# A change to a kernel

A Trainium2 kernel in raw Bass. Each change is traced through the code before it is run; then its result is given, and at the end why.

## The inputs

From the reference program:

~~~python
D_MODEL = 1024
BATCH = 1
SEQ = 256
DEPTH = 1
D_MIX = D_MODEL
C_CONV = D_MIX // 4
C_POOL = D_MIX // 4
C_ATTN = D_MIX - C_CONV - C_POOL
DIFF_HEADS = 4
DIFF_HEAD_DIM = C_ATTN // (2 * DIFF_HEADS)
CONV_WIDTH = 31
POOL_WINDOWS = (2, 4, 8, 16)
POOL_GROUP = C_POOL // len(POOL_WINDOWS)
N_IN = 2 * C_CONV + C_POOL + 3 * C_ATTN
N_EXPERT_GROUPS = 4
EXPERTS_PER_GROUP = 4
N_EXPERTS = N_EXPERT_GROUPS * EXPERTS_PER_GROUP
D_EXPERT = D_MODEL // 4
MOE_TOP_K = 2
ATTN_BLOCK = 128
NORM_EPS = 1e-6
DEPTH_2 = 2
HEAD_DIM = 64
A_Q_HEADS = 8
A_KV_HEADS = 2
WINDOW = 128
B_HEADS = 8
WIN_ROWS = 8
WIN_COLS = 16
QCOLS = 16
KCOLS = QCOLS + WIN_COLS
C_Q_HEADS = 8
C_KV_HEADS = 2
A_Q = A_Q_HEADS * HEAD_DIM
A_KV = A_KV_HEADS * HEAD_DIM
B_W = B_HEADS * HEAD_DIM
C_Q = C_Q_HEADS * HEAD_DIM
C_KV = C_KV_HEADS * HEAD_DIM
BRANCH_WIDTH = A_Q
N_BRANCH = 3
IN_SIZES = (A_Q, A_KV, A_KV, B_W, B_W, B_W, C_Q, C_KV, C_KV, N_BRANCH * D_MODEL)
D_FF = 2816
META = 16
BLOCK = 128
def setup_inputs(seed=0):
    out = dict(first_inputs(seed))
    for name, value in second_inputs(seed + 1).items():
        if name != "x":
            out[name + "_2"] = value
    return out
def setup_inputs(seed=0):
    import zlib
    import numpy as np
    out = dict(_drawn_inputs(seed))
    spreads = {}
    factors = {'conv_b': 3.695,
     'conv_ln_g': 4.726,
     'conv_ln_b': 7.047,
     'conv_pw_b': 3.74,
     'pool_scale': 3.844,
     'q_norm_g': 4.844,
     'k_norm_g': 4.341,
     'router_g_b': 8.0,
     'router_e_b': 8.0,
     'ffn1_norm_2': 6.122,
     'mix_norm_2': 8.0,
     'sink_a_2': 8.0,
     'rpb_b_2': 6.469,
     'qnorm_c_2': 8.0,
     'knorm_c_2': 8.0,
     'ffn2_norm_2': 6.295,
     'final_norm_2': 2.726}
    for name, (base, spread) in spreads.items():
        noise = np.random.default_rng([zlib.crc32(name.encode()), seed]).standard_normal(out[name].shape)
        drawn = base * np.exp(spread * noise) if base else spread * noise
        out[name] = __import__('jax').numpy.asarray(drawn.astype(out[name].dtype))
    for name, factor in factors.items():
        out[name] = (out[name] * factor).astype(out[name].dtype)
    return out
~~~

## The kernel

This version passes the check below. Parts that the changes do not touch are left out, as marked.

~~~python
from contextlib import ExitStack
import numpy as np
import concourse.bass as bass
from concourse import mybir
F32 = mybir.dt.float32
F32R = mybir.dt.float32r
I32 = mybir.dt.int32
ALU = mybir.AluOpType
ACT = mybir.ActivationFunctionType
AX = mybir.AxisListType
P = 128
D = 1024
KD = D // P
SEQ = 256
META = 16
L = SEQ + META
EPS = 1e-6
LAYERS = 2
HD = 64
FF = 2816
FT = FF // P
HEADS1 = 4
MOE_T = 4096 // P
MOE_HALF = MOE_T // 2
# ... lines 25 to 27 left out
RING = 4
AHEAD = 3
IN1, OUT1 = 18, 8
# ... lines 31 to 59 left out
IN1_AT = {e: c for c, e in enumerate(IN1_ORDER)}
KEYS_A, KEYS_B = (4, 5, 0, 1), (2, 3, 6, 7)
# ... lines 62 to 68 stand in the diff
PAIRS = 12
ST = L
# ... lines 71 to 77 left out
C_QN = C_G + 9 * KD
# ... lines 79 to 81 left out
C_PS = C_PWB + 2
C_QN1 = C_PS + 2
# ... lines 84 to 90 stand in the diff
M_SEL4 = M_SEL16 + 9 * 17
M_TAB = M_SEL4 + 16
M_MA = M_TAB + 4 * L
NM = M_MA + 3 * L
class Count:
    def __init__(self, start=0):
        self.n, self.term, self.stack = start, 0, []
    def up(self, k=1):
        self.n += k
        return k
    @property
    def now(self):
        return self.term + self.n
    def enter(self, i, per, first=0):
# ... lines 105 to 107 left out
    def leave(self, turns):
        n0, term, per, first = self.stack.pop()
        assert self.n - (n0 - first * per) == per, (self.n - (n0 - first * per), per)
        self.term, self.n = term, n0 + per * turns
def build(nc, stream, xT, cols, mats, b1mats, rpbz, u_rows, out):
    with ExitStack() as ctx:
        def sb(name, shape, dt=F32):
            return ctx.enter_context(nc.sbuf_tensor(name, shape, dt))
        def sem(name):
            return ctx.enter_context(nc.semaphore(name))
# ... lines 118 to 123 left out
        a_hi = sb("a_hi", [P, FT, L], F32R)
        a_lo = sb("a_lo", [P, FT, L], F32R)
        qk = sb("qk", [P, 18, L])
        G = sb("G", [P, GATE_T, L])
        v_tok = sb("v_tok", [P, 3, 6 * P])
        S_all = sb("S_all", [P, 8 * ST])
# ... lines 130 to 132 left out
        rstd = sb("rstd", [P, L])
        col = sb("col", [P, NC])
        mat = sb("mat", [P, NM])
        small = sb("small", [P, 256])
        router_w = sb("router_w", [P, KD, 20])
        PS = ctx.enter_context(nc.psum_tensor("PS", [P, 8, 512], F32))
        ident, ones = mat[:, M_ID:M_ID + P], mat[:, M_ONES:M_ONES + P]
        Gf = G[:, :, :].rearrange("p a b -> p (a b)")
        vstage = [G[:, 6, :], G[:, 7, :]]
        acc, sq, ms = G[:, 20, :], G[:, 21, :], G[:, 22, :]
        half_acc, half_sq = G[:, 18, :], G[:, 19, :]
        zero = small[:, 1:2]
# ... lines 145 to 148 left out
        Y = Gf[:, 5440:5952].rearrange("p (i t) -> p i t", i=2)
        YC = Gf[:, 5952:6464].rearrange("p (i t) -> p i t", i=2)
        qk_f = qk[:, :, :].rearrange("p a b -> p (a b)")
# ... lines 152 to 158 stand in the diff
        Sm = G[:, 21, :]
        PT_b = [PT[:, 0:512], PT[:, 512:1024]]
# ... lines 161 to 168 left out
        S_f = S_all[:, :]
# ... lines 170 to 176 left out
        head_sq = S_f[:, 0:4 * SEQ].rearrange("p (j t) -> p j t", j=4)
        o_tok = [S_f[:, 1536 + SEQ * i:1536 + SEQ * (i + 1)] for i in range(2)]
        eps_ms, lam_sum, lam_e, lam = small[:, 96:98], small[:, 98:100], small[:, 100:102], small[:, 102:103]
        head_ms, head_rs = small[:, 104:120], small[:, 120:136]
        root0, root1 = small[:, 136:152], small[:, 152:168]
# ... lines 182 to 187 stand in the diff
        chunk_used = sem("chunk_used")
        out_free = sem("out_free")
        aux_out, aux_free = sem("aux_out"), sem("aux_free")
        inputs_landed, consts_landed = sem("inputs_landed"), sem("consts_landed")
        x_hi_done, x_lo_done = sem("x_hi_done"), sem("x_lo_done")
        squares_summed, rstd_done = sem("squares_summed"), sem("rstd_done")
# ... lines 194 to 227 left out
            sem("alibi_landed"), sem("conv_w_landed"), sem("pool_consts_landed"), sem("tables_landed"))
        router_w_ready = sem("router_w_ready")
# ... lines 230 to 237 stand in the diff
        def bank(o):
            return (o + 2) % 4
# ... lines 240 to 249 left out
        def down_done(m, kt=FT):
            return (kt * (m + 1) - 1) // BLK
# ... lines 252 to 262 left out
        def pair_hi(act, l, p):
            act.wait_ge(pv_out, l * PAIRS + p + 1)
            act.activation(a_hi[:, p, 0:SEQ], PS[:, 7, 0:SEQ], ACT.Copy).then_inc(o_hi_done, 1)
        def m_out(a, m):
            return a[:, 4 * m:4 * m + 4, SEQ:L], PS[:, 6, 0:64].rearrange("p (t i) -> p t i", t=4)
        def m_hi(act, l, m):
            act.wait_ge(m_pv_out, l * 3 + m + 1)
            to, of = m_out(a_hi, m)
            act.activation(to, of, ACT.Copy).then_inc(m_hi_done, 1)
        def sig(act, ob, l, k, nt):
# ... lines 273 to 280 stand in the diff
        def b1c(hd, c, n=1):
            c += 76 if hd % 2 else 48
            return small[:, c:c + n]
        def pair_lo(dve, l, p):
            dve.wait_ge(o_hi_done, l * PAIRS + p + 1)
            dve.tensor_tensor(a_lo[:, p, 0:SEQ], PS[:, 7, 0:SEQ], a_hi[:, p, 0:SEQ].bitcast(F32),
                              ALU.subtract).then_inc(o_lo_done, 1)
# ... lines 288 to 339 left out
        def _(act):
            def split_hi(n, slot):
                if isinstance(n, int):
                    act.wait_ge(raw_landed[slot], 16 * (n // RING + 1))
                    if n >= RING:
                        act.wait_ge(chunk_used, n - RING + 1)
                else:
                    act.wait_ge(raw_landed[slot], 4 * n + (16 - 4 * slot))
                    act.wait_ge(chunk_used, n - (RING - 1))
                act.activation(w_hi[:, slot, :], raw[:, slot, :], ACT.Copy).then_inc(hi_done, 1)
            def norm_hi(v, m, o, n_tok=L):
                act.wait_ge(out_free, o + 1)
                act.activation(x_hi[:, m, 0:n_tok], h[:, m, 0:n_tok], ACT.Copy,
                               scale=col[:, bass.ds(C_G + v * KD + m, 1)]).then_inc(x_hi_done, 1)
            ff = Count()
            def ffn_up(c0, slot0, o, tiles, n_tok, one_split=False):
                def finish(b, f, k):
                    act.wait_ge(a_ready, ff.now + k)
                    act.activation(a_hi[:, bass.ds(f, 1), 0:n_tok], S_sb[:, b, 2:3, 0:n_tok], ACT.Copy)\
# ... lines 359 to 365 stand in the diff
                        if s == 2:
                            finish(0, f, 1)
                        if s % 2 == 1:
                            act.wait_ge(out_free, o + s)
                            act.activation(S_sb[:, s // 2, 0, 0:n_tok], S_sb[:, s // 2, 0, 0:n_tok], ACT.Silu).then_inc(act_done, 1)
                    ff.up(2)
                turn(c0, o, 0, True)
                with act.Fori(1, tiles // 2) as i:
                    ff.enter(i, 2, 1)
# ... lines 375 to 386 stand in the diff
                act.activation(x_hi[:, m, :], h[:, m, :], ACT.Copy,
                               scale=col[:, C_G + m:C_G + m + 1]).then_inc(x_hi_done, 1)
            for n in range(1, AHEAD):
                split_hi(n, n)
            def head_tile(c):
# ... lines 392 to 394 left out
                act.activation(qk[:, t, 0:SEQ], PS[:, c % 2, 0:SEQ], ACT.Copy).then_inc(qk_raw, 1)
# ... lines 396 to 408 left out
            def probs1_out(hd):
                act.wait_ge(turned1_done, hd + 1)
                for m in range(2):
                    at = 6 * P * (hd % 2) + 3 * P * m
# ... lines 413 to 428 left out
            def conv_out():
                e = "conv"
                act.wait_ge(misc_out, MISC_AT[e] + 1)
                for i in range(2):
                    ins = act.activation(Y[:, i, :], PS[:, misc_bank(e), i * SEQ:(i + 1) * SEQ], ACT.Identity,
# ... lines 434 to 442 left out
            def conv_silu():
                act.wait_ge(misc_free[misc_bank("conv_spread") % 2], misc_uses("conv_spread"))
                for i in range(2):
                    act.activation(Y[:, i, :], YC[:, i, :], ACT.Silu, scale=col[:, C_LNG + i:C_LNG + i + 1],
                                   bias=col[:, C_LNB + i:C_LNB + i + 1]).then_inc(conv_act, 1)
            def conv_mix_hi():
                act.wait_ge(misc_out, MISC_AT["pointwise"] + 1)
                for i in range(2):
                    act.activation(a_hi[:, i, 0:SEQ], PS[:, misc_bank("pointwise"), i * SEQ:(i + 1) * SEQ], ACT.Identity,
                                   bias=col[:, C_PWB + i:C_PWB + i + 1]).then_inc(conv_hi, 1)
            def pool_mix_hi():
                act.wait_ge(pool_out, 1)
# ... lines 455 to 460 stand in the diff
                if c == 6:
                    act.wait_ge(lam_exp, 1)
                    act.activation(lam_e, lam_sum, ACT.Exp).then_inc(lam_exp, 1)
# ... lines 464 to 502 left out
                if c < IN1 + OUT1 - 4:
                    split_hi(c + AHEAD, (c + AHEAD) % RING)
# ... lines 505 to 521 stand in the diff
                nt, units = tokens(l), meta_units(l)
                cb = l * LAYER_C + B1_CHUNKS
                ob = l * LAYER_O + B1_OUTS
                sl, bk = B2S, 0
                ffn_up(cb, sl, ob, FT, L)
# ... lines 527 to 631 left out
        def _(pe):
            ax = Count()
            def aux_begin():
                k = ax.n
                if not (isinstance(ax.now, int) and k < 4):
                    pe.wait_ge(aux_free, ax.now - 3)
                return 4 + k % 4
            def aux_end(mm):
                mm.then_inc(aux_out, ax.up())
# ... lines 641 to 645 left out
            def pe_out1(n, b, m, kt, first, last):
                slot = n % RING
                hi, lo = w_hi[:, slot, b * P:(b + 1) * P], w_lo[:, slot, b * P:(b + 1) * P]
                to, xh, xl = out1_acc(m), a_hi[:, kt, 0:SEQ], a_lo[:, kt, 0:SEQ]
# ... lines 650 to 661 stand in the diff
                mm.then_inc(chunk_used, 1)
            def stat(v):
# ... lines 664 to 674 stand in the diff
                            beside(s)
                turn(cb, ob, True)
                with pe.Fori(1, tiles // 2) as i:
                    turn(cb + i * 4, ob + i * 4, False)
            def down(cb, slot0, ob, bk0, kt, n_tok, abase, beside=None):
                blk = 0
                for m in range(KD):
                    for k in range(kt):
                        c, b = blk // BLK, blk % BLK
                        if b == 0:
                            pe.wait_ge(lo_done, cb + (c + 1))
                        if k == 0:
                            pe.wait_ge(out_free, ob + (m - 3))
                        if m == 0:
                            pe.wait_ge(a_lo_done, abase + (k + 1))
                        mm = product(PS[:, (bk0 + m) % 4, 0:n_tok], (slot0 + c) % RING, b,
                                     a_hi[:, k, 0:n_tok], a_lo[:, k, 0:n_tok], k == 0, k == kt - 1)
                        if b == BLK - 1:
                            mm.then_inc(chunk_used, 1)
                        blk += 1
                    if beside is not None:
                        beside(m)
# ... lines 697 to 901 left out
            for i in range(2):
                pe.wait_ge(in_free[i], IN1 // 2)
                pe.wait_ge(misc_free[i], len(MISC) // 2)
            for x, kt in enumerate(KEYS_A):
# ... lines 906 to 910 left out
                mm.then_inc(chunk_used, 1)
# ... lines 912 to 918 stand in the diff
                pe.wait_ge(lo_done, n + 1)
# ... lines 920 to 922 left out
                for m, x in order:
# ... lines 924 to 927 left out
                    if x == 3:
                        if m == 0:
                            mm.then_inc(out1_even, 1)
                        else:
# ... lines 932 to 956 stand in the diff
            def gates_cast(half):
# ... lines 958 to 971 stand in the diff
                ob += 2 * MOE_HALF + KD
                ab += MOE_HALF
            assert ax.n == B1_AUX, (ax.n, B1_AUX)
            castC_at = B1_AUX + CASTC_IN_LAYER
            for l in range(LAYERS):
# ... lines 977 to 979 left out
                sl, bk = B2S, B2B
# ... lines 981 to 1163 left out
        def _(dve):
            st = Count()
            ax = Count()
            def step(ins):
                ins.then_inc(dve_step, st.up())
                dve.wait_ge(dve_step, st.now)
            def split_lo(n, slot):
                dve.wait_ge(hi_done, n + 1)
                dve.tensor_tensor(w_lo[:, slot, :], raw[:, slot, :], w_hi[:, slot, :].bitcast(F32),
                                  ALU.subtract).then_inc(lo_done, 1)
            def norm_lo(v, m, n_tok=L):
                dve.wait_ge(x_hi_done, v * KD + (m + 1))
                dve.scalar_tensor_tensor(x_lo[:, m, 0:n_tok], h[:, m, 0:n_tok], col[:, bass.ds(C_G + v * KD + m, 1)],
                                         x_hi[:, m, 0:n_tok].bitcast(F32), ALU.mult, ALU.subtract).then_inc(x_lo_done, 1)
            def aux_bank():
                dve.wait_ge(aux_out, ax.now + 1)
                return 4 + ax.n % 4
            def inverse_root(x, y, done, k, t0=None, t1=None):
                n, r = x.shape[1], x.shape[0]
                if t0 is None:
                    t0, t1 = G[0:r, 21, 0:n], G[0:r, 23, 0:n]
                    dve.wait_ge(aux_free, ax.now)
                step(dve.tensor_scalar(t0.bitcast(I32), x.bitcast(I32), 1, None, ALU.logical_shift_right))
                step(dve.tensor_scalar(y.bitcast(I32), t0.bitcast(I32), -1.0, float(0x5F3759DF), ALU.mult, ALU.add))
                for i in range(3):
                    step(dve.tensor_tensor(t0, y, y, ALU.mult))
                    step(dve.scalar_tensor_tensor(t1, t0, -0.5, x, ALU.mult, ALU.mult))
                    ins = dve.scalar_tensor_tensor(y, t1, 1.5, y, ALU.add, ALU.mult)
                    if i < 2 or done is None:
                        step(ins)
                    else:
                        ins.then_inc(done, k)
            def mean_square(v):
                b = aux_bank()
                dve.tensor_scalar(ms, PS[:, b, 0:L], 1.0 / D, EPS, ALU.mult, ALU.add).then_inc(aux_free, ax.up())
                inverse_root(ms, rstd[:, :], rstd_done, 1)
                dve.wait_ge(rstd_done, v + 1)
            def residual(v, m, o, bk, coef, n_tok):
                dve.scalar_tensor_tensor(h[:, m, 0:n_tok], PS[:, bk, 0:n_tok], coef, h[:, m, 0:n_tok],
                                         ALU.mult, ALU.add).then_inc(out_free, 1)
                if v is not None:
# ... lines 1205 to 1211 stand in the diff
                                      a_hi[:, bass.ds(f, 1), 0:n_tok].bitcast(F32), ALU.subtract).then_inc(a_lo_done, 1)
# ... lines 1213 to 1219 stand in the diff
                        if s == 2:
                            finish(0, f, 1)
                        if first and s == 0 and v is not None:
                            mean_square(v)
                        b = s // 2
# ... lines 1225 to 1231 stand in the diff
                        if experts is None:
                            dve.tensor_tensor(S_sb[:, b, 1, 0:n_tok], ps, scale, ALU.mult).then_inc(out_free, 1)
                        else:
                            dve.tensor_tensor(up, PS[:, (bk0 + s) % 4:(bk0 + s) % 4 + 1, 0:n_tok], scale, ALU.mult).then_inc(out_free, 1)
                        dve.wait_ge(out_free, o + (s + 1))
                        dve.wait_ge(act_done, ff.now + (b + 1))
# ... lines 1238 to 1246 left out
            def down(cb, slot0, ob, bk0, kt, coef, v, n_tok, beside=None):
                for c in range(kt * KD // BLK):
                    split_lo(cb + (c + AHEAD), (slot0 + c + AHEAD) % RING)
                    for m in range(KD):
                        if down_done(m, kt) == c:
                            dve.wait_ge(chunk_used, cb + (c + 1))
                            residual(v, m, ob + m, (bk0 + m) % 4, coef, n_tok)
                            if beside is not None:
                                beside(m)
# ... lines 1256 to 1287 left out
                misc_read("stat", dve.tensor_scalar(eps_ms.unsqueeze(2), PS[:, b, L:L + 4].rearrange("p (u x) -> p u x", u=2)[:, :, 0:1],
                                                    EPS / D, EPS * EPS, ALU.mult, ALU.add))
# ... lines 1290 to 1395 left out
            def out1_tile(m):
                if m % 2 == 0:
                    dve.wait_ge(out1_even, m // 2 + 1)
                else:
                    dve.wait_ge(chunk_used, IN1 + 4 + m // 2 + 1)
                dve.scalar_tensor_tensor(h[:, m, 0:SEQ], out1_acc(m), 1.0, h[:, m, 0:SEQ], ALU.mult, ALU.add).then_inc(out_free, 1)
                dve.wait_ge(out_free, m + 1)
            for c in range(IN1 + OUT1):
# ... lines 1404 to 1464 left out
                if c < IN1 + OUT1 - 4:
                    split_lo(c + AHEAD, (c + AHEAD) % RING)
# ... lines 1467 to 1541 stand in the diff
                ob += 2 * MOE_HALF + KD
            assert ax.n == B1_AUX
            dve.memset(biasB[:, :, :, SEQ:L], 0.0).then_inc(setup_done, 1)
            dve.wait_ge(tables_landed, 16)
            for l in range(LAYERS):
# ... lines 1547 to 1549 left out
                sl, bk = B2S, B2B
# ... lines 1551 to 1720 left out
        def _(pool):
            st = Count()
            def step(ins):
                ins.then_inc(pool_step, st.up())
                pool.wait_ge(pool_step, st.now)
            def sum_squares(o, n=KD):
                for m in range(n):
                    if o is not None:
                        pool.wait_ge(out_free, o + (m + 1))
                    if m == 0:
                        step(pool.tensor_tensor(acc, h[:, 0, :], h[:, 0, :], ALU.mult))
                        continue
                    step(pool.tensor_tensor(sq, h[:, m, :], h[:, m, :], ALU.mult))
                    ins = pool.tensor_tensor(acc, acc, sq, ALU.add)
                    if m < n - 1:
                        step(ins)
                    else:
                        ins.then_inc(squares_summed, 1)
# ... lines 1739 to 1752 left out
            for t in range(2):
# ... lines 1754 to 1756 left out
                for g in range(2 * t + 2):
                    nxt, r0 = (UW, UQ)[g % 2], 2 * w - 1
                    p0 = 64 if g == 2 * t + 1 else 0
                    step(pool.tensor_tensor(nxt[p0:P, t, r0:L], last[p0:P, t, r0:L], last[p0:P, t, r0 - w:L - w], ALU.add))
                    if g >= 2 * t:
                        step(pool.tensor_tensor(pooled_in[p0:p0 + 64, t, :], nxt[p0:p0 + 64, t, 16:L],
# ... lines 1763 to 1769 stand in the diff
                nt, units = tokens(l), meta_units(l)
                ob = l * LAYER_O + B1_OUTS
                sum_squares(ob + FFN_UP)
                SWAPS = [(k, e) for k, e in enumerate(QKV_EVENT_LIST) if e[0] in ("swapA", "swapC")]
                for n, (k, (what, i)) in enumerate(SWAPS):
                    tab = M_TAB + (0 if what == "swapA" else 2 * L)
                    pool.wait_ge(aux_free, l * LAYER_A + (B1_AUX + 1 + k + 1))
# ... lines 1777 to 1869 left out
def kernel(**inputs):
# ... lines 1871 to 1875 left out
    at = 0
# ... lines 1877 to 1889 left out
    for kt in KEYS_A:
        put(w[:, kt])
    put(w[:, KEYS_B, :, :].reshape(-1, P, P))
    for half in range(2):
# ... lines 1894 to 1906 left out
        qa, ka, va, qb, kb, vb, qc, kc, vc, gates = np.split(w, np.cumsum([512, 128, 128, 512, 512, 512, 512, 128, 128]), axis=1)
# ... lines 1908 to 1910 left out
        put(np.stack([tiles(x) for x in wb], 1).reshape(-1, P, P))
# ... lines 1912 to 1915 left out
    col = np.zeros((P, NC), f)
# ... lines 1917 to 1924 left out
    for l in range(LAYERS):
        col[:, C_QN + 2 * l] = np.tile(a["qnorm_c_2"][l], 2)
        col[:, C_QN + 2 * l + 1] = np.tile(a["knorm_c_2"][l], 2)
        col[:, C_SINK + 9 * l:C_SINK + 9 * l + 8] = a["sink_a_2"][l][None, :]
        col[:, C_SINK + 9 * l + 8] = np.repeat(a["sink_a_2"][l], META)
    for at_, name in ((C_CONVB, "conv_b"), (C_LNG, "conv_ln_g"), (C_LNB, "conv_ln_b"), (C_PWB, "conv_pw_b"), (C_PS, "pool_scale")):
        col[:, at_:at_ + 2] = by_tile(a[name][0])
    col[:, C_QN1] = np.tile(a["q_norm_g"][0], 2)
    col[:, C_QN1 + 1] = np.tile(a["k_norm_g"][0], 2)
# ... lines 1934 to 1940 stand in the diff
    b1[:, :2560] = block1_constants()
# ... lines 1942 to 1962 left out
    u_rows = nc.dram_tensor("u_rows", (2, P, UW_T), F32, kind="Internal").ap()
# ... lines 1964 to 1966 left out
~~~

## The check

Each version is built for the chip and then run in the instruction-level simulator with its race detector on. The run must end, and the outputs must be finite and agree with the reference within bounds. A version can fail by a data race, a semaphore race, a deadlock, NaN or inf, wrong values, a read of memory that it has not written, or a refusal by the build. The simulator fills memory that was never written with NaN and refuses most reads of bytes that still belong to an earlier tile.

## Change 1, to the kernel above

~~~diff
--- before.py
+++ after.py
@@ -62,7 +62,7 @@
 MISC = ["stat", "sum0", "spread0", "spread1", "v0", "conv", "conv_mean", "conv_var", "sum1", "conv_spread",
         "spread2", "spread3", "v1", "pointwise"]
 MISC_AT = {e: i for i, e in enumerate(MISC)}
-B1_EVENTS = [("stat", 1), ("router", 0), ("router_turn", 0), ("gates_turn", 0)] + [("gates_cast", e) for e in range(8)]
+B1_EVENTS = [("router", 0), ("gates_turn", 0)] + [("gates_cast", e) for e in range(8)]
 B1E = {e: i for i, e in enumerate(B1_EVENTS)}
 B1_AUX = len(B1_EVENTS)
 TAPS, TAP_T, UW_T = 8, 284, 288
@@ -84,7 +84,9 @@
 C_SUB = C_QN1 + 2
 C_LAM = C_SUB + 1
 C_RB = C_LAM + 4
-C_RW = C_RB + 1
+C_FIRST = C_RB + 20
+C_SEL = C_FIRST + 4
+C_RW = C_SEL + 16
 NC = C_RW + KD * 20
 M_ID, M_ONES, M_PA, M_PC = 0, P, 2 * P, 3 * P
 M_SEL16 = 4 * P
@@ -152,7 +154,8 @@
         v_stage = qk[:, 8:10, 0:SEQ]
         UP, UQ, pooled_in = qk[:, 10:12, :], qk[:, 12:14, :], qk[:, 14:16, 0:SEQ]
         o_part, square_out = qk[:, 16, 0:SEQ], qk[:, 17, 0:SEQ]
-        gates_T = qk[0:16, 16, 0:SEQ]
+        gates_T = a_hi[0:48, 20, 0:SEQ]
+        gate_sel = a_lo[0:48, 20, 0:16]
         PTf = PT[:, 0:816]
         S_sb = S_all[:, 0:6 * L].rearrange("p (b n t) -> p b n t", b=2, n=3)
         S4 = S_all[:, 0:8 * ST].rearrange("p (u b q t) -> p u b q t", u=2, b=2, q=2)
@@ -182,6 +185,9 @@
         o_ssq, o_rs = small[:, 168:176], small[:, 176:184]
         conv_ms, conv_rs = small[:, 184:186], small[:, 186:188]
         qk_gain = small[:, 188:190]
+        squares = qk[:, 0:KD, 0:SEQ]
+        def router_cols(at, n):
+            return S_f[:, 1664 + at:1664 + at + n]
         gates_bc = Gf[:, 0:16 * SEQ].rearrange("p (e t) -> p e t", e=16)
         raw_landed = [sem(f"raw_landed{s}") for s in range(RING)]
         hi_done, lo_done = sem("hi_done"), sem("lo_done")
@@ -230,8 +236,9 @@
         dve_step, act_step, pool_step = sem("dve_step"), sem("act_step"), sem("pool_step")
         lam_products, lam_exp, exp1_done, logits1_ready = (
             sem("lam_products"), sem("lam_exp"), sem("exp1_done"), sem("logits1_ready"))
-        router_exp, router_logits, router_centred, gates_ready = (
-            sem("router_exp"), sem("router_logits"), sem("router_centred"), sem("gates_ready"))
+        router_exp, router_centred, gates_ready = sem("router_exp"), sem("router_centred"), sem("gates_ready")
+        h_squared, rs_ready, gates_hi = sem("h_squared"), sem("rs_ready"), sem("gates_hi")
+        rstd_spread = sem("rstd_spread")
         out_ready = sem("out_ready")
         stored = sem("stored")
         block = ctx.enter_context(nc.Block())
@@ -273,8 +280,6 @@
             j = (k % 3) * KD + k // 3
             act.wait_ge(out_free, ob + (FFN_UP + KD + QKV_T + j + 1))
             act.activation(G[:, j, 0:nt], G[:, j, 0:nt], ACT.Sigmoid).then_inc(gate_sig, 1)
-        def small_g():
-            return small[:, 60:68]
         def B1S(hd, m, qt, k):
             off = (hd % 2) * 6 * P + m * 3 * P + qt * P
             return S_f[:, off:off + k]
@@ -359,7 +364,7 @@
                        .then_inc(a_hi_done, 1)
                 def turn(c, o, f, first):
                     for s in range(4):
-                        if not (first and s == 0 and one_split):
+                        if not (first and s < 2 and one_split):
                             split_hi(c + (s + AHEAD), (slot0 + s + AHEAD) % RING)
                         if s == 0 and not first:
                             finish(1, f - 1, 0)
@@ -375,12 +380,14 @@
                     turn(c0 + i * 4, o + i * 4, i * 2, False)
                     ff.leave(tiles // 2 - 1)
                 finish(1, tiles - 1, 0)
-            def down(c0, slot0, o, kt, v):
+            def down(c0, slot0, o, kt, v, beside=None):
                 for c in range(kt * KD // BLK):
                     split_hi(c0 + (c + AHEAD), (slot0 + c + AHEAD) % RING)
                     for m in range(KD):
                         if down_done(m, kt) == c and v is not None:
                             norm_hi(v, m, o + m)
+                        if down_done(m, kt) == c and beside is not None:
+                            beside(m)
             split_hi(0, 0)
             act.wait_ge(inputs_landed, 32)
             for m in range(KD):
@@ -455,6 +462,9 @@
                 for i in range(2):
                     act.activation(a_hi[:, 2 + i, 0:SEQ], PS[:, pair_bank(2, 0), i * SEQ:(i + 1) * SEQ], ACT.Copy,
                                    scale=col[:, C_PS + i:C_PS + i + 1]).then_inc(pool_hi, 1)
+            def h_square(m):
+                act.wait_ge(out_free, m + 1)
+                act.activation(squares[:, m, :], h[:, m, 0:SEQ], ACT.Square).then_inc(h_squared, 1)
             for c in range(IN1 + OUT1):
                 if 0 < c <= IN1 and IN1_ORDER[c - 1][0] in "qk":
                     head_tile(c - 1)
@@ -505,17 +515,36 @@
                     continue
                 j = c - (IN1 + OUT1 - 4)
                 norm_hi(1, 2 * j, 2 * j)
-                split_hi(c + AHEAD, (c + AHEAD) % RING)
+                h_square(2 * j)
+                if j < 3:
+                    split_hi(c + AHEAD, (c + AHEAD) % RING)
                 norm_hi(1, 2 * j + 1, 2 * j + 1)
-            split_hi(IN1 + OUT1 + AHEAD, (IN1 + OUT1 + AHEAD) % RING)
+                h_square(2 * j + 1)
+            for n in (IN1 + OUT1 + 2, IN1 + OUT1 + 3):
+                split_hi(n, n % RING)
+            act.activation(gate_sel, col[0:48, C_SEL:C_SEL + 16], ACT.Copy)
+            act.activation(router_cols(420, 1), zero, ACT.Exp)
+            act.wait_ge(rstd_spread, 1)
+            act.activation(rstd[:, 0:SEQ], PS[:, 7, 0:SEQ], ACT.Copy).then_inc(rstd_done, 1)
             act.wait_ge(router_centred, 1)
-            act.activation(small_g(), small_g(), ACT.Exp).then_inc(router_exp, 1)
+            act.activation(router_cols(196, 8), router_cols(196, 8), ACT.Exp).then_inc(router_exp, 1)
             act.wait_ge(router_centred, 2)
-            act.activation(small[:, 90:92], small[:, 90:92], ACT.Exp).then_inc(router_exp, 1)
+            act.activation(router_cols(204, 10), router_cols(204, 10), ACT.Exp).then_inc(router_exp, 1)
+            split_hi(IN1 + OUT1 + 4, (IN1 + OUT1 + 4) % RING)
+            act.wait_ge(aux_out, B1E["gates_turn", 0] + 1)
+            act.activation(gates_T, PS[0:48, 5, 0:SEQ], ACT.Copy).then_inc(gates_hi, 1)
+            def gates_out(half):
+                for e in range(4 * half, 4 * half + 4):
+                    k = B1E["gates_cast", e]
+                    act.wait_ge(aux_out, k + 1)
+                    act.activation(gates_bc[:, 2 * e:2 * e + 2, :], PS[:, 4 + k % 4, 0:512].rearrange("p (u t) -> p u t", u=2),
+                                   ACT.Copy).then_inc(aux_free, 1)
+            gates_out(0)
             cb, ob = IN1 + OUT1, OUT1
             for half in range(2):
                 ffn_up(cb, cb % RING, ob, MOE_HALF, SEQ, half == 0)
-                down(cb + 2 * MOE_HALF, (cb + 2 * MOE_HALF) % RING, ob + 2 * MOE_HALF, MOE_HALF, 2 if half else None)
+                down(cb + 2 * MOE_HALF, (cb + 2 * MOE_HALF) % RING, ob + 2 * MOE_HALF, MOE_HALF, 2 if half else None,
+                     None if half else (lambda m: gates_out(1) if m == 1 else None))
                 cb += MOE_C
                 ob += 2 * MOE_HALF + KD
             for l in range(LAYERS):
@@ -650,12 +679,14 @@
                 pe.matmul(to, hi, xh, start=first, stop=False, skip_group_check=True)
                 pe.matmul(to, hi, xl, start=False, stop=False, skip_group_check=True)
                 return pe.matmul(to, lo, xh, start=False, stop=last, skip_group_check=True)
-            def chunk8(n, slot, o, bk, n_tok, xh, xl, ready=None, lag=4):
+            def chunk8(n, slot, o, bk, n_tok, xh, xl, ready=None, lag=4, within=None):
                 pe.wait_ge(lo_done, n + 1)
                 if not isinstance(o, int) or o >= lag:
                     pe.wait_ge(out_free, o - (lag - 1))
                 ps = PS[:, bk, 0:n_tok]
                 for kt in range(KD):
+                    if kt == KD - 2 and within is not None:
+                        within()
                     if ready is not None:
                         pe.wait_ge(ready[0], ready[1] + (kt + 1))
                     mm = product(ps, slot, kt, xh[:, kt, 0:n_tok], xl[:, kt, 0:n_tok], kt == 0, kt == KD - 1)
@@ -664,11 +695,12 @@
                 b = aux_begin()
                 pe.wait_ge(squares_summed, v + 1)
                 aux_end(pe.matmul(PS[:, b, 0:L], ones, acc, start=True, stop=True))
-            def ffn_up(cb, slot0, ob, bk0, tiles, n_tok, v=None, beside=None, ready=None):
+            def ffn_up(cb, slot0, ob, bk0, tiles, n_tok, v=None, beside=None, ready=None, within=None):
                 def turn(c, o, first):
                     for s in range(4):
                         chunk8(c + s, (slot0 + s) % RING, o + s, (bk0 + s) % 4, n_tok, x_hi, x_lo,
-                               (x_lo_done, v * KD) if first and s == 0 and v is not None else ready if first and s == 0 else None)
+                               (x_lo_done, v * KD) if first and s == 0 and v is not None else ready if first and s == 0 else None,
+                               within=within if first and s == 0 else None)
                         if first and s == 0 and v is not None:
                             stat(v)
                         if first and beside is not None:
@@ -912,7 +944,9 @@
                 beside_in(n)
             def router(k):
                 pe.wait_ge(out_free, k + 1)
-                return pe.matmul(PS[0:20, 5, 0:SEQ], router_w[:, k, :], h[:, k, 0:SEQ], start=(k == 0), stop=(k == KD - 1))
+                for u in range(2):
+                    pe.matmul(PS[:, 4, 32 * u:32 * u + 20], h[:, k, u * P:(u + 1) * P], router_w[:, k, :],
+                              start=(k == 0 and u == 0), stop=(k == KD - 1), skip_group_check=True)
             pe.wait_ge(router_w_ready, 1)
             for j in range(KD // 2):
                 n = IN1 + 4 + j
@@ -932,25 +966,31 @@
                             mm.then_inc(chunk_used, 1)
                         if j > 0:
                             router(2 * j + m - 2)
-            def after_first_chunk():
-                stat(1)
-                aux_begin()
+            def router_end():
                 router(KD - 2)
-                aux_end(router(KD - 1))
+                router(KD - 1)
+                b = aux_begin()
+                pe.wait_ge(squares_summed, 2)
+                for u in range(2):
+                    pe.matmul(PS[:, b, 64 + 2 * u:66 + 2 * u], acc[:, u * P:(u + 1) * P], ones[:, 0:2], start=False, stop=False,
+                              skip_group_check=True)
+                pe.wait_ge(h_squared, KD)
+                for u in range(2):
+                    mm = pe.matmul(PS[:, b, 64 + 2 * u:66 + 2 * u], squares[:, KD - 1, u * P:(u + 1) * P], ones[:, 0:2],
+                                   start=False, stop=True, skip_group_check=True)
+                aux_end(mm)
             def beside_first_turn(s):
-                if s == 0:
-                    after_first_chunk()
-                if s == 2:
-                    b = aux_begin()
-                    pe.wait_ge(router_logits, 1)
-                    for t in range(2):
-                        mm = pe.transpose(PS[:, b, 20 * t:20 * t + 20], S_f[0:20, t * P:(t + 1) * P], ident[0:20, 0:20])
-                    aux_end(mm)
+                if s == 1:
+                    pe.wait_ge(rs_ready, 1)
+                    for u in range(2):
+                        mm = pe.matmul(PS[:, 7, u * P:(u + 1) * P], router_cols(402 + u, 1).to_broadcast([P, P]), ident,
+                                       start=True, stop=True, skip_group_check=True)
+                    mm.then_inc(rstd_spread, 1)
                 if s == 3:
                     b = aux_begin()
-                    pe.wait_ge(gates_ready, 2)
-                    for t in range(2):
-                        mm = pe.transpose(PS[0:16, b, t * P:(t + 1) * P], S_f[:, 600 + 16 * t:616 + 16 * t], ident)
+                    pe.wait_ge(gates_ready, 1)
+                    for u in range(2):
+                        mm = pe.transpose(PS[0:48, b, u * P:(u + 1) * P], router_cols(272 + 64 * u, 48), ident)
                     aux_end(mm)
                     pe.wait_ge(aux_free, B1E["gates_turn", 0] + 1)
                     gates_cast(0)
@@ -958,14 +998,13 @@
                 for e in range(4 * half, 4 * half + 4):
                     b = aux_begin()
                     for u in range(2):
-                        mm = pe.matmul(PS[:, b, u * SEQ:(u + 1) * SEQ],
-                                       ident[0:16, 2 * e + u:2 * e + u + 1].to_broadcast([16, P]),
-                                       gates_T, start=True, stop=True)
+                        mm = pe.matmul(PS[:, b, u * SEQ:(u + 1) * SEQ], gate_sel[:, 2 * e + u:2 * e + u + 1].to_broadcast([48, P]),
+                                       gates_T, start=True, stop=True, skip_group_check=True)
                     aux_end(mm)
             cb, ob, ab = IN1 + OUT1, OUT1, 0
             for half in range(2):
                 ffn_up(cb, cb % RING, ob, bank(ob), MOE_HALF, SEQ, beside=None if half else beside_first_turn,
-                       ready=None if half else (x_lo_done, KD))
+                       ready=None if half else (x_lo_done, KD), within=None if half else router_end)
                 down(cb + 2 * MOE_HALF, (cb + 2 * MOE_HALF) % RING, ob + 2 * MOE_HALF, bank(ob + 2 * MOE_HALF),
                      MOE_HALF, SEQ, ab, beside=None if half else (lambda m: gates_cast(1) if m == 1 else None))
                 cb += MOE_C
@@ -1205,7 +1244,7 @@
                     dve.wait_ge(out_free, o + 1)
                     norm_lo(v, m)
             ff = Count()
-            def ffn_up(cb, slot0, ob, bk0, tiles, n_tok, v=None, experts=None, one_split=False):
+            def ffn_up(cb, slot0, ob, bk0, tiles, n_tok, v=None, experts=None, one_split=False, beside=None):
                 def finish(b, f, k):
                     dve.wait_ge(a_hi_done, ff.now + k)
                     dve.tensor_tensor(a_lo[:, bass.ds(f, 1), 0:n_tok], S_sb[:, b, 2:3, 0:n_tok],
@@ -1213,7 +1252,7 @@
                 def turn(c, o, i, first):
                     f = i * 2
                     for s in range(4):
-                        if not (first and s == 0 and one_split):
+                        if not (first and s < 2 and one_split):
                             split_lo(c + (s + AHEAD), (slot0 + s + AHEAD) % RING)
                         if s == 0 and not first:
                             finish(1, f - 1, 0)
@@ -1225,7 +1264,11 @@
                         dve.wait_ge(chunk_used, c + (s + 1))
                         ps = PS[:, (bk0 + s) % 4, 0:n_tok]
                         if s % 2 == 0:
+                            if first and s == 0 and experts == 0:
+                                dve.wait_ge(rstd_done, 2)
                             dve.tensor_tensor(S_sb[:, b, 0, 0:n_tok], ps, rstd[:, 0:n_tok], ALU.mult).then_inc(out_free, 1)
+                            if first and s == 0 and beside is not None:
+                                beside()
                             continue
                         scale = rstd[:, 0:n_tok] if experts is None else gates_bc[:, bass.ds(i + experts, 1), :]
                         up = S_sb[:, b, 1:2, 0:n_tok]
@@ -1467,75 +1510,80 @@
                     continue
                 j = c - (IN1 + OUT1 - 4)
                 out1_tile(2 * j)
+                if j > 0:
+                    norm_lo(1, 2 * j - 1)
+                if j < 3:
+                    split_lo(c + AHEAD, (c + AHEAD) % RING)
+                out1_tile(2 * j + 1)
                 norm_lo(1, 2 * j)
-                split_lo(c + AHEAD, (c + AHEAD) % RING)
-                out1_tile(2 * j + 1)
-                norm_lo(1, 2 * j + 1)
-            split_lo(IN1 + OUT1 + AHEAD, (IN1 + OUT1 + AHEAD) % RING)
-            mean_square(1)
+            norm_lo(1, KD - 1)
+            split_lo(IN1 + OUT1 + 2, (IN1 + OUT1 + 2) % RING)
+            LG = router_cols(0, 40).rearrange("p (r x) -> p r x", r=10)
+            LGt = router_cols(0, 40).rearrange("p (t r x) -> p t r x", t=2, r=5)
+            o1, o2, rest = (router_cols(40 + 40 * i, 40).rearrange("p (r x) -> p r x", r=10) for i in range(3))
+            o1t = router_cols(40, 40).rearrange("p (t r x) -> p t r x", t=2, r=5)
+            m1, m2, first = router_cols(160, 10), router_cols(170, 10), router_cols(180, 10)
+            g_exp = router_cols(196, 8).rearrange("p (t x) -> p t x", t=2)
+            diff = router_cols(204, 10)
+            gp, den, w2 = router_cols(214, 2), router_cols(216, 10), router_cols(226, 10)
+            gates = router_cols(236, 32).rearrange("p (t r x) -> p t r x", t=2, r=4)
+            gates2 = router_cols(272, 128).rearrange("p (t y e) -> p t y e", t=2, y=2)
+            ms_t, rs_t, t0_t, t1_t = (router_cols(400 + 2 * i, 2) for i in range(4))
+            rank = col[:, C_FIRST:C_FIRST + 4].unsqueeze(1).to_broadcast([P, 10, 4])
+            step(dve.memset(router_cols(272, 128), 0.0))
             b = aux_bank()
-            dve.tensor_tensor(S_f[0:20, 0:SEQ], PS[0:20, b, 0:SEQ], rstd[0:20, 0:SEQ], ALU.mult).then_inc(aux_free, ax.up())
+            step(dve.tensor_scalar(ms_t.unsqueeze(2), PS[:, b, 64:68].rearrange("p (u x) -> p u x", u=2)[:, :, 0:1], 1.0 / D, EPS,
+                                   ALU.mult, ALU.add))
+            inverse_root(ms_t, rs_t, rs_ready, 1, t0_t, t1_t)
+            dve.wait_ge(rs_ready, 1)
+            step(dve.scalar_tensor_tensor(router_cols(0, 20), PS[:, b, 0:20], rs_t[:, 0:1], col[:, C_RB:C_RB + 20], ALU.mult, ALU.add))
+            dve.scalar_tensor_tensor(router_cols(20, 20), PS[:, b, 32:52], rs_t[:, 1:2], col[:, C_RB:C_RB + 20], ALU.mult, ALU.add)\
+               .then_inc(aux_free, ax.up())
+            split_lo(IN1 + OUT1 + 3, (IN1 + OUT1 + 3) % RING)
             dve.wait_ge(aux_free, ax.now)
-            dve.tensor_scalar(S_f[0:20, 0:SEQ], S_f[0:20, 0:SEQ], col[0:20, C_RB:C_RB + 1], None, ALU.add)\
-               .then_inc(router_logits, 1)
-            b = aux_bank()
-            LG = S_f[:, 512:552]
-            dve.tensor_copy(LG, PS[:, b, 0:40]).then_inc(aux_free, ax.up())
-            dve.wait_ge(aux_free, ax.now)
-            LG3 = LG.rearrange("p (t x) -> p t x", t=2)
-            first_of = S_f[:, 640:644]
-            for i in range(4):
-                step(dve.memset(S_f[:, 640 + i:641 + i], float(4 - i)))
             def first_max(src, top, onehot):
                 step(dve.tensor_reduce(top, src, AX.X, ALU.max))
-                step(dve.tensor_tensor(onehot, src, top.unsqueeze(2).to_broadcast([P, 2, 4]), ALU.is_equal))
-                step(dve.tensor_tensor(onehot, onehot, first_of.unsqueeze(1).to_broadcast([P, 2, 4]), ALU.mult))
-                step(dve.tensor_reduce(S_f[:, 644:646], onehot, AX.X, ALU.max))
-                step(dve.tensor_tensor(onehot, onehot, S_f[:, 644:646].unsqueeze(2).to_broadcast([P, 2, 4]), ALU.is_equal))
-            def v24(off):
-                return S_f[:, off:off + 8].rearrange("p (t x) -> p t x", t=2)
-            mg, og, le, o1, o2 = S_f[:, 646:648], v24(648), v24(656), v24(664), v24(672)
-            m1, m2, gp, den = S_f[:, 680:682], S_f[:, 682:684], S_f[:, 684:686], S_f[:, 686:688]
-            grp = LG3[:, :, 0:4]
-            first_max(grp, mg, og)
-            dve.tensor_tensor(small_g().rearrange("p (t x) -> p t x", t=2), grp, mg.unsqueeze(2).to_broadcast([P, 2, 4]),
-                              ALU.subtract).then_inc(router_centred, 1)
-            t4 = S_f[:, 700:732].rearrange("p (t e g) -> p t e g", t=2, e=4)
-            for t in range(2):
-                step(dve.tensor_tensor(t4[:, t], LG3[:, t, 4:20].rearrange("p (g e) -> p e g", g=4),
-                                       og[:, t].unsqueeze(1).to_broadcast([P, 4, 4]), ALU.mult))
-            step(dve.tensor_reduce(le, t4, AX.X, ALU.add))
-            first_max(le, m1, o1)
-            t24 = v24(732)
-            step(dve.scalar_tensor_tensor(t24, o1, -1.0e30, le, ALU.mult, ALU.add))
-            first_max(t24, m2, o2)
-            dve.tensor_tensor(small[:, 90:92], m2, m1, ALU.subtract).then_inc(router_centred, 1)
-            dve.wait_ge(router_exp, 1)
-            step(dve.tensor_reduce(gp, small_g().rearrange("p (t x) -> p t x", t=2), AX.X, ALU.add))
-            dve.wait_ge(router_exp, 2)
-            step(dve.tensor_scalar(den, small[:, 90:92], 1.0, None, ALU.add))
-            step(dve.tensor_tensor(den, den, gp, ALU.mult))
-            step(dve.reciprocal(den, den))
-            step(dve.tensor_tensor(gp, den, small[:, 90:92], ALU.mult))
-            step(dve.tensor_tensor(o1, o1, den.unsqueeze(2).to_broadcast([P, 2, 4]), ALU.mult))
-            step(dve.tensor_tensor(o2, o2, gp.unsqueeze(2).to_broadcast([P, 2, 4]), ALU.mult))
-            step(dve.tensor_tensor(o1, o1, o2, ALU.add))
-            for t in range(2):
-                gt = S_f[:, 600 + 16 * t:616 + 16 * t].rearrange("p (g e) -> p g e", g=4)
-                dve.tensor_tensor(gt, o1[:, t].unsqueeze(1).to_broadcast([P, 4, 4]),
-                                  og[:, t].unsqueeze(2).to_broadcast([P, 4, 4]), ALU.mult).then_inc(gates_ready, 1)
-            b = aux_bank()
-            dve.tensor_copy(gates_T, PS[0:16, b, 0:SEQ]).then_inc(aux_free, ax.up())
+                step(dve.tensor_tensor(onehot, src, top.unsqueeze(2).to_broadcast([P, 10, 4]), ALU.is_equal))
+                step(dve.tensor_tensor(onehot, onehot, rank, ALU.mult))
+                step(dve.tensor_reduce(first, onehot, AX.X, ALU.max))
+                step(dve.tensor_tensor(onehot, onehot, first.unsqueeze(2).to_broadcast([P, 10, 4]), ALU.is_equal))
+            first_max(LG, m1, o1)
+            dve.tensor_tensor(g_exp.unsqueeze(2), LGt[:, :, 0:1, :],
+                              m1.rearrange("p (t r) -> p t r", t=2)[:, :, 0:1].unsqueeze(3).to_broadcast([P, 2, 1, 4]), ALU.subtract)\
+               .then_inc(router_centred, 1)
+            def router_gates():
+                step(dve.scalar_tensor_tensor(rest, o1, -1.0e30, LG, ALU.mult, ALU.add))
+                first_max(rest, m2, o2)
+                dve.tensor_tensor(diff, m2, m1, ALU.subtract).then_inc(router_centred, 1)
+                dve.wait_ge(router_exp, 1)
+                step(dve.tensor_reduce(gp, g_exp, AX.X, ALU.add))
+                dve.wait_ge(router_exp, 2)
+                step(dve.tensor_scalar(den, diff, 1.0, None, ALU.add))
+                step(dve.tensor_tensor(den.rearrange("p (t r) -> p t r", t=2), den.rearrange("p (t r) -> p t r", t=2),
+                                       gp.unsqueeze(2).to_broadcast([P, 2, 5]), ALU.mult))
+                step(dve.reciprocal(den, den))
+                step(dve.tensor_tensor(w2, den, diff, ALU.mult))
+                step(dve.tensor_tensor(rest, o1, den.unsqueeze(2).to_broadcast([P, 10, 4]), ALU.mult))
+                step(dve.tensor_tensor(o2, o2, w2.unsqueeze(2).to_broadcast([P, 10, 4]), ALU.mult))
+                step(dve.tensor_tensor(rest, rest, o2, ALU.add))
+                step(dve.tensor_tensor(gates, router_cols(120, 40).rearrange("p (t r x) -> p t r x", t=2, r=5)[:, :, 1:5, :],
+                                       o1t[:, :, 0:1, :].rearrange("p t y x -> p t (y x)").unsqueeze(3).to_broadcast([P, 2, 4, 4]),
+                                       ALU.mult))
+                dve.tensor_tensor(gates2[:, :, :, 0:16], router_cols(236, 32).rearrange("p (t e) -> p t e", t=2).unsqueeze(2)
+                                  .to_broadcast([P, 2, 2, 16]), rs_t.unsqueeze(2).unsqueeze(3).to_broadcast([P, 2, 2, 16]), ALU.mult)\
+                   .then_inc(gates_ready, 1)
+                split_lo(IN1 + OUT1 + 4, (IN1 + OUT1 + 4) % RING)
+                b = aux_bank()
+                dve.wait_ge(gates_hi, 1)
+                dve.tensor_tensor(gates_T[32:48, :], PS[32:48, b, 0:SEQ], gates_T[32:48, :].bitcast(F32), ALU.subtract)\
+                   .then_inc(aux_free, ax.up())
+                gates_cast(0)
             def gates_cast(half):
-                for e in range(4 * half, 4 * half + 4):
-                    b = aux_bank()
-                    dve.tensor_tensor(gates_bc[:, 2 * e:2 * e + 2, :], PS[:, b, 0:512].rearrange("p (u t) -> p u t", u=2),
-                                      rstd[:, 0:SEQ].unsqueeze(1).to_broadcast([P, 2, SEQ]), ALU.mult).then_inc(aux_free, ax.up())
+                ax.up(4)
                 dve.wait_ge(aux_free, ax.now)
-            gates_cast(0)
             cb, ob = IN1 + OUT1, OUT1
             for half in range(2):
-                ffn_up(cb, cb % RING, ob, bank(ob), MOE_HALF, SEQ, None, half * 8, half == 0)
+                ffn_up(cb, cb % RING, ob, bank(ob), MOE_HALF, SEQ, None, half * 8, half == 0, None if half else router_gates)
                 down(cb + 2 * MOE_HALF, (cb + 2 * MOE_HALF) % RING, ob + 2 * MOE_HALF, bank(ob + 2 * MOE_HALF),
                      MOE_HALF, 1.0, 2 if half else None, SEQ, None if half else (lambda m: gates_cast(1) if m == 1 else None))
                 cb += MOE_C
@@ -1763,7 +1811,13 @@
                                                 invcount[p0:p0 + 64, t, :], ALU.mult))
                     last, w = nxt, 2 * w
                 pool.tensor_tensor(pooled_in[:, t, :], pooled_in[:, t, :], UP[:, t, 16:L], ALU.subtract).then_inc(pooled, 1)
-            sum_squares(0)
+            for m in range(1, KD - 1):
+                pool.wait_ge(h_squared, m + 1)
+                ins = pool.tensor_tensor(acc[:, 0:SEQ], squares[:, 0, :] if m == 1 else acc[:, 0:SEQ], squares[:, m, :], ALU.add)
+                if m < KD - 2:
+                    step(ins)
+                else:
+                    ins.then_inc(squares_summed, 1)
             sum_squares(B1_OUTS - KD)
             pool.wait_ge(tables_landed, 16)
             for l in range(LAYERS):
@@ -1934,7 +1988,10 @@
     col[:, C_SUB] = a["attn_sub_norm_g"][0]
     for k, name in enumerate(("lambda_q1", "lambda_k1", "lambda_q2", "lambda_k2")):
         col[:64, C_LAM + k] = a[name][0]
-    col[:20, C_RB] = np.concatenate([a["router_g_b"][0], a["router_e_b"][0]])
+    col[:, C_RB:C_RB + 20] = np.concatenate([a["router_g_b"][0], a["router_e_b"][0]])[None, :]
+    col[:, C_FIRST:C_FIRST + 4] = np.arange(4, 0, -1)[None, :]
+    for e in range(16):
+        col[[e, 32 + e], C_SEL + e] = 1.0
     rw = np.concatenate([a["router_g_w"][0], a["router_e_w"][0]], axis=1)
     col[:, C_RW:] = rw.reshape(KD, P, 20).transpose(1, 0, 2).reshape(P, -1)
     b1 = np.zeros((P, 2048 + 512 + 512 + 256 + 2048), f)
~~~

### Trace

1. Hunks in order.
   - `B1_EVENTS`: stat and router_turn go. `B1_AUX` falls from 12 to 10: router 0, gates_turn 1, casts 2..9.
   - `col`: `C_RB` widens to 20, and `C_FIRST` (4) and `C_SEL` (16) are added.
   - `gates_T` moves to `a_hi[0:48, 20]`; `gate_sel` is in `a_lo[0:48, 20]`; `squares` is qk rows 0..7; `router_cols` is `S_f[1664+]`.
   - Semaphores: `h_squared`, `rs_ready`, `gates_hi`, `rstd_spread` are new; `router_logits` is gone.
   - ACT: `one_split` skips two splits; squares, the `gate_sel` copy, one exp, the rstd copy, the gates_T copy and `gates_out` are added.
   - PE: the router becomes token-major in bank 4 with sums in columns 64..67; the rstd spread uses bank 7; `within` is added; casts use `gate_sel`.
   - DVE: the router is rewritten, with part of it `beside` the first chunk.
   - Pool: sums squares 0..6. Host: new columns are filled.

2. Split counts. The loop makes splits 3..24 for c<22, then j=0..2 gives 25, 26, 27. ACT then does 28 and 29, and later 30; DVE does 28, 29 after the logits, and 30 in `router_gates`. The MoE starts at c=26, so turn s=0 would split 29 and s=1 would split 30. `s < 2 and one_split` skips exactly those, and s=2 takes 31. Nothing is missed or doubled.

3. Router accumulation in bank 4. Only k=0, u=0 has start. The Trainium skill's page on PSUM says `first_mm` clears bits over the whole 2 KiB bank on the quadrants written. M=128, so columns 32..51 and 64..67 are clear on all partitions. Their first matmul overwrites and later ones add. Sums: Pool adds squares 0..6 (m=1..6, signalling at m=6), and PE adds `squares[:, KD-1]` after `h_squared` 8. All eight tiles are counted once. DVE reads columns 64 and 66, both written.

4. Does the moved norm order break the chain? DVE runs out1 0, split 25, out1 1, lo 0; then out1 2, lo 1, split 26, out1 3, lo 2; ending with lo 7. The x_lo counts still go up by tile. Split 26 waits for `chunk_used` 23, which is the PE chunk before. PE's router(k) waits for `out_free` k+1, up to k=5 inside the out1 loop; 6 and 7 are in `router_end` at kt=6 of chunk 26. No wait there depends on that chunk's end.

5. Deadlock in the first turn. DVE leaves logits only after `aux_out` 1, issued within chunk 26. Its rs goes to `rs_ready`; PE takes that after chunk 27, whose `lo_done` 28 was met at j=2. ACT has splits 28 and 29 out before waiting for `rstd_spread`; split 29 needs `chunk_used` 26, the last out1 chunk. DVE's first MoE product waits for `rstd_done` 2 from ACT. Chunk 28 needs split_lo 28 and chunk 29 needs split_lo 29, both before `router_gates`. PE at s=2 and s=3 needs `out_free` 7 and 8, already there after out1. Then `gates_ready` frees the transposes. ACT's split_hi 30 needs `chunk_used` 27 and precedes its `aux_out` 2 wait; DVE's split_lo 30 follows. `gates_hi`, `aux_free` 2, casts, `gates_out(0)`, and DVE's wait for 6 follow in line. No cycle.

6. Bank 7: is the spread safe against cast e=1 (k=3)? `aux_begin` does not wait for k=3. PE waits for `aux_free` 2 first; DVE gives that after waiting for `rstd_done` 2, so ACT's read of bank 7 is finished. Bank 5: ACT reads, then `gates_hi`, then DVE reads, then `aux_free`; cast k=5 follows. Bank 4 at k=4 follows `aux_free` 1. Second half: k=6..9 wait for 3..6, all ACT increments already made. ACT's `gates_out(1)` stands after chunk 3 of down, where PE's m=1 finishes; splits up to chunk 6 are out by then.

7. Two engines raise `aux_free`: can a wait be met by the wrong increment? DVE makes 1 and 2; PE waits for 2 before casting; ACT makes 3..6 afterwards. DVE's `ax.up(4)` waits for 6, then 10, before any later own increment. The order is fixed. `rstd_done` goes DVE 1, ACT 2, DVE 3, also chained through `rs_ready` and `rstd_spread`.

8. Memory. `router_cols` starts at 1664; `S_sb` ends at 1632; the last column is 2084 of 2176. It overlays `o_tok`, whose results were consumed before out1 finished. Internal ranges: first 180..190, g_exp 196..204, diff 204..214, den 216..226, gates 236..268, gates2 272..400, rs 402..404. None overlap. MoE tiles use a_hi rows 0..15, so row 20 stays intact until the second half's casts.

9. Is `gate_sel` published, having no increment? It precedes ACT's rstd copy and gates_T copy; the latter raises `gates_hi`, which reaches PE through DVE. The page on PSUM calls the ScalarE queue strict FIFO, yet FIFO issue alone is not completion. Two later ACT waits (`router_centred` 1 and 2) and several completed ACT instructions lie between, so ordinary in-order engine retirement covers it. This is a small remaining doubt.

10. Values. The transpose puts gates on partitions 0..15, zeros on 16..31 (from the memset) and a second copy on 32..47. ACT writes the rounded copy; DVE replaces 32..47 with the remainder, PSUM minus `gates_T`, with equal start partitions. `gate_sel` has ones at e and 32+e, so the cast restores hi plus lo. rs is folded in per token, replacing the old rstd factor. The spread matmul yields rs[n] on every row. `first_max` with ranks 4..1 keeps the first maximum; den is 1+exp(diff) times the group sum. `o1` is not overwritten before the group mask reads it. All match the old formulas.

11. Legality. `gates2` has three free dims on each operand. The DVE scalar-operand page of the Trainium skill gives `s3s3d3_tt` as three 3-D patterns, and the SBUF partition comes from dim 0 separately, so it fits. The F32R stationary with step 0 is new: the old broadcast was F32. The Trainium skill does not say it is barred.

12. The 12 to 10 change shifts the aux bank phase for the layers: stat(2) has k=10, bank 6 rather than 4. It waits for `aux_free` 7, the release of k=6 in that bank. `castC_at` and Pool's wait are derived from `B1_AUX`. The layers' fixed banks 6 and 7 and the waits around them are left out.

13. Weighing: no printed line fails. The riskiest new access is PE's cast into bank 7 after ACT's rstd read, closed by `pe.wait_ge(aux_free, B1E["gates_turn", 0] + 1)`. Doubt remains over the hidden layer banks and the broadcast F32R operand. The forecast is a pass.

Verdict before the run: it passes the check (chance of passing: 76 in 100).

### Result

The version passed the check. It also gave the right result on a Trainium2 chip.

## Why change 1 passed

A near version failed with a data race:

~~~text
RaceCondition: Single-core race (core 0)
WRITE(S_all) without proper synchronization with prior op WRITE(S_all) which is Activation instruction #123, but this WRITE is only synchronized with Activation instructions through #120.
Prior Instruction I-450 : ACT Activation out=[dt.float32@S_all_set+2068:[[2176, 128], [1, 1]]] in=[dt.float32@small_set+1:[[256, 128], [1, 1]], 0, 1, 0] func=ActivationFunctionType.Exp 
[cut]
~~~

From that version to this one (the hunks that bear on the fault; 5 others are left out):

~~~diff
--- before.py
+++ after.py
@@ -523,7 +524,7 @@
                 split_hi(n, n % RING)
             act.activation(gate_sel, col[0:48, C_SEL:C_SEL + 16], ACT.Copy)
-            act.activation(router_cols(404, 1), zero, ACT.Exp)
-            act.wait_ge(aux_out, B1E["rstd_spread", 0] + 1)
-            act.activation(rstd[:, 0:SEQ], PS[:, 5, 0:SEQ], ACT.Copy).then_inc(rstd_done, 1)
+            act.activation(router_cols(420, 1), zero, ACT.Exp)
+            act.wait_ge(rstd_spread, 1)
+            act.activation(rstd[:, 0:SEQ], PS[:, 7, 0:SEQ], ACT.Copy).then_inc(rstd_done, 1)
             act.wait_ge(router_centred, 1)
             act.activation(router_cols(196, 8), router_cols(196, 8), ACT.Exp).then_inc(router_exp, 1)
~~~

The easiest place to break was the added table-warming write, `act.activation(router_cols(420, 1), zero, ACT.Exp)`. Nothing reads it and it carries no increment.

`router_cols` starts at 1664, so it writes column 2084. The DVE root scratch is `ms_t, rs_t, t0_t, t1_t`, columns 400 to 407 after 1664, that is 2064 to 2071. The other router columns lie below 2064.

The near version wrote `router_cols(404, 1)`, column 2068, which the message prints as `S_all_set+2068`. In the layout printed here that is `t0_t`'s first column. `inverse_root(ms_t, rs_t, rs_ready, 1, t0_t, t1_t)` writes it on DVE, so this is likely the second write; the message does not name it. The message says that the second write was synchronized with ACT only through #120, and the Exp is #123. The next ACT increment after the Exp was the rstd copy's. That copy waits for the spread matmul, which in the version printed here needs `rs_ready`, raised only after the root. If the near version's spread, which is not printed, also followed the root, no ACT increment could order the Exp before the root's write.

Moving the column removes the shared bytes. The rule comes from the message: two engines' writes to the same bytes need a wait, even where one value is discarded. The move to bank 7 and `rstd_spread` did not cure this. Bank 7 is protected separately, by `pe.wait_ge(aux_free, B1E["gates_turn", 0] + 1)`.

The trace in hindsight. Steps 3 to 7 carried the forecast; recounted, their numbers hold. Step 8 came nearest to the real risk: it counted the last column, 2084. But its list stopped at "rs 402..404", leaving out `t0_t` and `t1_t` at 404 to 407, and never set the Exp against them. "None overlap" is still true. 

Step 9 rested on a guess about retirement. In the checker the later increment `gates_hi` sufficed. The chip's right result does not prove the ordering. Step 8's "consumed before out1 finished" and step 12's layer banks rest on left-out lines. The pass closes those for this run, and shows that the build accepts the broadcast F32R operand of step 11.

To carry over. When an added dummy activation writes a throwaway column, compare that column with every scratch slice of the other engines, including the temporaries passed to a helper, and look for a wait between the two writes.
